# A change to a kernel

A Trainium2 kernel in raw Bass. Each change is traced through the code before it is run; then its result is given, and at the end why.

## The inputs

From the reference program:

~~~python
D_MODEL = 1024
BATCH = 1
SEQ = 1024
DEPTH = 1
CHUNK = 64
N_META = 16
Q_BLOCK = 128
NEG_INF = -1e30
RMS_EPS = 1e-6
ROPE_BASE = 10000.0
MLA_HEADS = 8
MLA_Q_LORA = 256
MLA_KV_LORA = 128
MLA_NOPE = 64
MLA_ROPE = 32
MLA_V = 64
DSA_HEADS = 8
DSA_HEAD_DIM = 64
IDX_HEADS = 8
IDX_DIM = 64
K_SEL_MAX = 256
REL_BUCKETS = 32
REL_MAX_DIST = 128
N_GROUPS = 4
EXPERTS_PER_GROUP = 8
N_EXPERTS = N_GROUPS * EXPERTS_PER_GROUP
TOP_K_EXPERTS = 2
D_EXPERT = 256
MOE_BLOCK = 128
IN_SPLITS = (
    MLA_Q_LORA,
    MLA_KV_LORA,
    MLA_ROPE,
    DSA_HEADS * DSA_HEAD_DIM,
    DSA_HEADS * DSA_HEAD_DIM,
    DSA_HEADS * DSA_HEAD_DIM,
    IDX_HEADS * IDX_DIM,
    IDX_DIM,
    IDX_HEADS,
    D_MODEL,
    D_MODEL,
)
IN_COLS = (MLA_Q_LORA + MLA_KV_LORA + MLA_ROPE + 3 * DSA_HEADS * DSA_HEAD_DIM
           + IDX_HEADS * IDX_DIM + IDX_DIM + IDX_HEADS + 2 * D_MODEL)
kernel_name = "hybrid_mla_dsa_hmoe_chunk_causal"
_drawn_inputs = setup_inputs
def setup_inputs(seed: int = 0) -> dict:
    key = jax.random.key(seed)
    ks = jax.random.split(key, 24)
    f32 = jnp.float32
    nrm = lambda k, shape, fan: jax.random.normal(k, shape, f32) * (fan ** -0.5)
    gain = lambda k, shape: 1.0 + 0.05 * jax.random.normal(k, shape, f32)
    H_A_OUT = MLA_HEADS * MLA_V
    H_B_OUT = DSA_HEADS * DSA_HEAD_DIM
    return {
        "x": jax.random.normal(ks[0], (BATCH, SEQ, D_MODEL), f32),
        "meta_tokens": jax.random.normal(ks[1], (N_META, D_MODEL), f32),
        "norm_mix_g": gain(ks[2], (DEPTH, D_MODEL)),
        "w_in": nrm(ks[3], (DEPTH, D_MODEL, IN_COLS), D_MODEL),
        "mla_cq_norm_g": gain(ks[4], (DEPTH, MLA_Q_LORA)),
        "mla_ckv_norm_g": gain(ks[5], (DEPTH, MLA_KV_LORA)),
        "w_mla_uq": nrm(ks[6], (DEPTH, MLA_Q_LORA, MLA_HEADS * (MLA_NOPE + MLA_ROPE)), MLA_Q_LORA),
        "w_mla_ukv": nrm(ks[7], (DEPTH, MLA_KV_LORA, MLA_HEADS * (MLA_NOPE + MLA_V)), MLA_KV_LORA),
        "w_branch_a": nrm(ks[8], (DEPTH, H_A_OUT, D_MODEL), H_A_OUT),
        "w_branch_b": nrm(ks[9], (DEPTH, H_B_OUT, D_MODEL), H_B_OUT),
        "w_out": nrm(ks[10], (DEPTH, D_MODEL, D_MODEL), D_MODEL),
        "rel_bias": 0.5 * jax.random.normal(ks[11], (REL_BUCKETS, DSA_HEADS), f32),
        "norm_ffn_g": gain(ks[12], (DEPTH, D_MODEL)),
        "w_router_group": nrm(ks[13], (DEPTH, D_MODEL, N_GROUPS), D_MODEL),
        "b_router_group": 0.01 * jax.random.normal(ks[14], (DEPTH, N_GROUPS), f32),
        "w_router_expert": nrm(ks[15], (DEPTH, D_MODEL, N_EXPERTS), D_MODEL),
        "b_router_expert": 0.01 * jax.random.normal(ks[16], (DEPTH, N_EXPERTS), f32),
        "w_exp_gate": nrm(ks[17], (DEPTH, N_EXPERTS, D_MODEL, D_EXPERT), D_MODEL),
        "w_exp_up": nrm(ks[18], (DEPTH, N_EXPERTS, D_MODEL, D_EXPERT), D_MODEL),
        "w_exp_down": nrm(ks[19], (DEPTH, N_EXPERTS, D_EXPERT, D_MODEL), D_EXPERT),
        "norm_final_g": gain(ks[20], (D_MODEL,)),
    }
def setup_inputs(seed=0):
    import zlib
    import numpy as np
    out = dict(_drawn_inputs(seed))
    spreads = {}
    factors = {'mla_cq_norm_g': 3.721,
     'mla_ckv_norm_g': 3.914,
     'b_router_group': 13.826,
     'b_router_expert': 13.754,
     'rel_bias': 3.605}
    for name, (base, spread) in spreads.items():
        noise = np.random.default_rng([zlib.crc32(name.encode()), seed]).standard_normal(out[name].shape)
        drawn = base * np.exp(spread * noise) if base else spread * noise
        out[name] = __import__('jax').numpy.asarray(drawn.astype(out[name].dtype))
    for name, factor in factors.items():
        out[name] = (out[name] * factor).astype(out[name].dtype)
    return out
~~~

## The kernel

This version passes the check below. Parts that the changes do not touch are left out, as marked.

~~~python
from contextlib import ExitStack
import numpy as np
import concourse.bass as bass
from concourse import mybir
ALU = mybir.AluOpType
ACT = mybir.ActivationFunctionType
AX = mybir.AxisListType
F32 = mybir.dt.float32
F32R = mybir.dt.float32r
BF16 = mybir.dt.bfloat16
I32 = mybir.dt.int32
P = 128
D = 1024
T = 1024
META = 16
L = META + T
KT = D // P
# ... lines 18 to 20 left out
QL, KVL, ROPE, NOPE, VD = 256, 128, 32, 64, 64
H = 8
# ... lines 23 to 26 left out
BUCKETS, MAXD = 32, 128
# ... lines 28 to 32 left out
REL = L + P
# ... lines 34 to 37 left out
def constants():
# ... lines 39 to 50 left out
    for at, table in ((K_COS, np.cos(ang)), (K_SIN, np.sin(ang))):
# ... lines 52 to 61 left out
    hot = np.zeros((BUCKETS, REL), np.float32)
    hot[bucket, np.arange(REL)] = 1.0
    return c, hot
def hybrid_layer(nc, a, out):
    ctx = ExitStack()
    with ctx:
        base = (nc.sbuf_base if isinstance(nc.sbuf_base, int) else nc.sbuf_base()) + 31 & ~31
        def at(name, shape, dt, off):
            return nc.alloc_sbuf_tensor_at(name, shape, dt, offset=base + off)
        in_use = []
        def sem(name):
            in_use.append(nc.alloc_semaphore(name=name))
            return in_use[-1]
        def recycle():
            with nc.Block() as blk:
                @blk.gpsimd
                def _(pool):
# ... lines 79 to 88 left out
        def dram(name, shape, dt):
            return nc.dram_tensor(name, shape, dt, kind="Internal").ap()
        ps = ctx.enter_context(nc.psum_tensor("ps", [P, 8, 512], F32))
# ... lines 92 to 97 stand in the diff
        xn2_d = dram("xn2_d", (T, D), F32)
        ys_d = dram("ys_d", (2 * T, D), F32)
# ... lines 100 to 106 left out
        R_H, R_Q, R_K, R_V = 12288, 12288 + 33280, 12288 + 33280 + 32768, 12288 + 2 * 33280 + 32768
        R_M = R_V + 18432
        R_S = R_M + 9472
        R_W = R_S + 18944
        R_X = R_W + 33280
# ... lines 112 to 144 left out
        KTa = at("KTa", [P, H, L], F32, R_K)
# ... lines 146 to 153 left out
        hot = at("hot", [BUCKETS, REL], F32, R_S + 12288)
        rb32 = at("rb32", [BUCKETS, H], F32, R_S + 16960)
        wiT = at("wiT", [P, L], F32, R_M)
        relf = at("relf", [H, REL], F32, R_M + 4160)
# ... lines 158 to 163 left out
        kw_raw, kw_rest = (at(nm, [P, KT, 72], dt, R_I + 41088) for nm, dt in (("kw_raw", F32), ("kw_rest", F32R)))
        kw_lead = at("kw_lead", [P, KT, 72], F32R, R_I + 41088 + 2304)
        g_raw, g_rest, g_lead = ([at(f"g_{nm}{k}", [P, KT, 256], dt, R_W + 16384 * k + off) for k in range(2)]
                                 for nm, dt, off in (("raw", F32, 0), ("rest", F32R, 0), ("lead", F32R, 8192)))
# ... lines 168 to 170 left out
        lr_raw, lr_rest = (at(nm, [P, KT, LR], dt, R_I + 12480) for nm, dt in (("lr_raw", F32), ("lr_rest", F32R)))
        lr_lead = at("lr_lead", [P, KT, LR], F32R, R_I + 12480 + 13312)
        cqT = at("cqT", [P, 2, T], F32, R_X)
        ckvT = at("ckvT", [P, L], F32, R_X + 8192)
        krT = at("krT", [P, L], F32, R_X + 12352)
        lrn = [at(f"lrn{k}", [P, LR], F32, R_X + 16512 + 1664 * k) for k in range(2)]
        rtmp = at("rtmp", [P, 4, H, 16], F32, R_OT)
# ... lines 178 to 184 stand in the diff
        KH = [at(f"KH{k}", [P, L], F32R, R_H + 16640 + 4160 * k) for k in range(2)]
        KL = [at(f"KL{k}", [P, L], F32R, R_H + 16640 + 8320 + 4160 * k) for k in range(2)]
# ... lines 187 to 195 left out
        scale_a = float((NOPE + ROPE) ** -0.5)
# ... lines 197 to 218 left out
        item_of = {item: q for q, item in enumerate(items)}
# ... lines 220 to 225 left out
        def chunks(w):
            edge = 0 if w <= 512 else w // 2 if w <= 1024 else (w - 512) // 2
            cuts = [0] + list(range(edge, w, 512)) * (edge > 0) + [w]
# ... lines 229 to 238 stand in the diff
            sem, ["s_kww", "s_kwh", "s_kwl", "s_wh", "s_wl", "s_lrw", "s_lrh", "s_lrl"])
        s_ij, s_ie, s_il, s_wp, s_wi, s_lg, s_re, s_sc = map(
            sem, ["s_ij", "s_ie", "s_il", "s_wp", "s_wi", "s_lg", "s_re", "s_sc"])
        s_gj, s_ge, s_tk, s_fl, s_uw = map(sem, ["s_gj", "s_ge", "s_tk", "s_fl", "s_uw"])
        s_gds = [sem(f"s_gd{k}") for k in range(4)]
        s_lsq, s_lv, s_lrs, s_lsc, s_lc, s_ln, s_kz = map(
            sem, ["s_lsq", "s_lv", "s_lrs", "s_lsc", "s_lc", "s_ln", "s_kz"])
        s_qp, s_qn, s_qc, s_qt, s_qea, s_qed, s_kv, s_kva, s_kvd, s_h0, s_h1 = map(
            sem, ["s_qp", "s_qn", "s_qc", "s_qt", "s_qea", "s_qed", "s_kv", "s_kva", "s_kvd", "s_h0", "s_h1"])
# ... lines 248 to 250 left out
        def search(dve, done, k, turns):
            per = nsel + 4
            with dve.Fori(0, turns) as it:
                dve.wait_ge(done, it * per + k)
                for i in range(first, NB):
                    count(dve, i, candf[:, i:i + 1], ALU.is_ge).then_inc(done, 1)
                dve.wait_ge(done, it * per + (k + nsel))
                dve.tensor_scalar(rej[:, first:NB], cnt[:, first:NB], KSEL - 0.5, bitf[:, 0:1],
                                  ALU.is_lt, ALU.mult).then_inc(done, 1)
                dve.wait_ge(done, it * per + (k + nsel + 1))
                dve.tensor_scalar(bitf[:, :], bitf[:, :], 0.5, None, ALU.mult).then_inc(done, 1)
                dve.wait_ge(done, it * per + (k + nsel + 2))
                dve.tensor_copy(biti[:, :], bitf[:, :]).then_inc(done, 1)
                dve.wait_ge(done, it * per + (k + nsel + 3))
                dve.scalar_tensor_tensor(cand[:, first:NB], cand[:, first:NB], biti[:, 0:1],
                                         rej[:, first:NB], ALU.bitwise_xor,
                                         ALU.bitwise_xor).then_inc(done, 1)
            k += turns * per
            dve.wait_ge(done, k)
            return k
        with block() as blk:
            @blk.sync
            def _(sp):
                def rows_in(b):
                    if b >= 4:
                        sp.wait_ge(s_xn, b - 3)
                    src = a["x"][0, P * b:P * (b + 1), :] if b < NB else a["meta_tokens"]
                    sp.dma_start(xb[b % 4][0:rows[b], :], src).then_inc(s_xs[b % 4], 16)
# ... lines 279 to 293 stand in the diff
                    rows_in(b)
                with nc.allow_non_contiguous_dma("index key weights, 288 bytes a row"):
                    sp.dma_start(kw_raw[:, :, :], w_in[:, :, C_KI:C_KI + 72]).then_inc(s_kww, 16)
                sp.dma_start(gcq[:, :], a["mla_cq_norm_g"][0].rearrange("(k p) -> p k", p=P),
# ... lines 298 to 305 stand in the diff
                for n, (kind, p, t, (lo, hi)) in enumerate(jobs):
# ... lines 307 to 313 left out
                    elif kind == "q":
                        dst, src = qb_d[2 * (p - 12) + t, :, lo - META:hi - META], src[:, 0:hi - lo]
                    elif kind == "k":
# ... lines 317 to 320 left out
                    if n == last_job[p]:
                        if p + 2 < NP:
                            piece_in(p + 2)
# ... lines 324 to 331 stand in the diff
                    r = rows[b]
                    pe.wait_ge(s_xn, b + 1)
                    for half in range(2):
                        n = 2 * b + half
                        if n >= 4:
                            pe.wait_ge(s_hl, n - 3)
                        for k in range(4):
                            c = P * (4 * half + k)
                            mm = pe.transpose(ps[:, n % 4, P * k:P * k + r], xn[b % 2][0:r, c:c + P],
                                              ident[0:r, 0:r])
                        mm.then_inc(s_tr, 1)
                def three(dst, x, y, k):
# ... lines 344 to 350 stand in the diff
                    if n >= 4:
                        pe.wait_ge(s_il, 2 * (n - 3))
                    if kind == "q":
                        pe.wait_ge(s_wl, p + 1)
                        rows_out, (lo, hi) = P, halves[part]
                        wl, wr_, c = g_lead[p], g_rest[p], slice(P * t, P * (t + 1))
                    else:
                        pe.wait_ge(s_kwl, 1)
                        rows_out, (lo, hi) = 72, thirds[part]
                        wl, wr_, c = kw_lead, kw_rest, slice(0, 72)
                    pe.wait_ge(s_hl, 18 if kind == "k" else 8 * (part + 1))
# ... lines 362 to 368 stand in the diff
                    if 0 in ks:
                        if n == first_job[p]:
                            pe.wait_ge(s_wl, p + 1)
# ... lines 372 to 377 left out
                    w_lead, w_rest = (w[p % 2] for w in (g_lead, g_rest))
                    for k in ks:
                        rows_h = (hHi[:, k, lo:hi], hLo[:, k, lo:hi])
                        if kind == "v":
                            mm = three(ps[0:hi - lo, bank, 0:256], rows_h, (w_lead[:, k, :], w_rest[:, k, :]), k)
                        else:
                            c = slice(P * t, P * (t + 1))
                            mm = three(ps[:, bank, 0:hi - lo], (w_lead[:, k, c], w_rest[:, k, c]), rows_h, k)
                    if KT - 1 in ks:
                        mm.then_inc(s_gj, 1)
                def latents(q, b):
# ... lines 389 to 391 left out
                    for k in range(KT):
# ... lines 393 to 395 left out
                def latent_rows(q, b):
                    r, bank = rows[b], item_bank(q)
                    pe.wait_ge(s_ge, q - 7)
                    pe.wait_ge(s_ln, b + 1)
# ... lines 400 to 420 stand in the diff
                    mm = pe.transpose(ps[:, 7, H * b:H * (b + 1)], wiT[64:72, cols[b]:cols[b] + P],
                                      ident[64:72, 64:72])
                mm.then_inc(s_wp, 1)
                for n, (i, h) in enumerate(steps):
# ... lines 425 to 427 left out
                    for part, keys in enumerate((KiHi, KiLo)):
                        for lo, hi in chunks(WID[i])[1]:
                            mm = pe.matmul(flat[:, o + lo:o + hi], Qi2[:, h, P * i:P * (i + 1)],
                                           keys[:, lo:hi], start=(part == 0), stop=(part == 1))
                    mm.then_inc(s_lg, 1)
                    if n % 2 == 1:
                        q, k = divmod(n // 2, KT)
                        job(q, q, [k])
                pe.wait_ge(s_re, NSTEP)
                for q in range(EARLY, NI):
                    kind, n = items[q]
                    if kind == "job":
                        job(q, n, range(KT))
                    elif kind == "lr":
# ... lines 442 to 444 left out
                def q_transposes(b):
# ... lines 446 to 449 left out
                    for h in range(H):
                        mm = pe.transpose(ps[0:QKD, 2 * (b % 2) + h // 4, P * (h % 4):P * (h % 4 + 1)],
# ... lines 452 to 458 stand in the diff
                    o = (4 + 2 * (b % 2)) * 512
                    for c, n in ((0, 512), (512, 256)):
                        for k in range(2):
                            mm = pe.matmul(flat[:, o + c:o + c + n], cqT[:, k, P * b:P * (b + 1)],
                                           wuq[:, k, c:c + n], start=(k == 0), stop=(k == 1))
                    mm.then_inc(s_qp, 1)
# ... lines 465 to 485 stand in the diff
                dve.wait_ge(s_qt, b + 1)
# ... lines 487 to 501 stand in the diff
            def _(act):
                def lead(p):
                    act.wait_ge(s_gws[p % 2], 16 * (p // 2 + 1))
                    if p >= 2:
                        act.wait_ge(s_wl, p - 1)
                    act.copy(g_lead[p % 2][:, :, :], g_raw[p % 2][:, :, :]).then_inc(s_wh, 1)
                def rows_lead(b):
                    r = rows[b]
                    for half in range(2):
                        n = 2 * b + half
                        act.wait_ge(s_tr, n + 1)
                        src = ps[:, n % 4, :].rearrange("p (k n) -> p k n", k=4)[:, :, 0:r]
                        act.copy(hHi[:, 4 * half:4 * half + 4, cols[b]:cols[b] + r], src).then_inc(s_hh, 1)
                def idx_out(n):
                    kind, p, t, part = idx_jobs[n]
                    act.wait_ge(s_ij, n + 1)
                    bank = ps[:, 4 + n % 4, :]
                    if kind == "q":
                        for u in range(2):
                            act.copy(Qi2[64 * u:64 * (u + 1), 4 * p + 2 * t + u, 512 * part:512 * (part + 1)],
                                     bank[64 * u:64 * (u + 1), :]).then_inc(s_ie, 1)
                    else:
                        lo, hi = thirds[part]
                        act.copy(wiT[64:72, lo:hi], bank[64:72, 0:hi - lo]).then_inc(s_wp, 1)
                        for u in range(2):
                            act.copy(KiHi[64 * u:64 * (u + 1), lo:hi], bank[0:64, 0:hi - lo]).then_inc(s_ie, 1)
                def job_out(q, n):
# ... lines 529 to 537 left out
                    elif kind == "k":
                        act.copy(dst, src).then_inc(s_ge, 1)
                    else:
                        act.copy(stage[n % 4][0:hi - lo, 0:256], ps[0:hi - lo, item_bank(q), 0:256]).then_inc(s_ge, 1)
                    if n == first_job[p] + 1 and 3 <= p < NP - 1:
                        lead(p + 1)
                def latents_out(q, b):
                    r = rows[b]
                    bank = ps[0:r, item_bank(q), :]
# ... lines 547 to 549 left out
                    act.copy(lrn[b % 2][0:r, :], bank[:, 0:LR]).then_inc(s_lsq, 1)
# ... lines 551 to 555 left out
                    else:
                        act.copy(ss[0:r, 2 * b:2 * b + 1], con[0:r, 0:1]).then_inc(s_lsq, 1)
# ... lines 558 to 562 left out
                def latent_rows_out(q, b):
                    r, bank = rows[b], ps[:, item_bank(q), :]
                    act.wait_ge(s_gj, q + 1)
                    if b < NB:
                        for k in range(2):
                            act.activation(cqT[:, k, P * b:P * (b + 1)], bank[:, P * k:P * (k + 1)], ACT.Copy,
                                           scale=gcq[:, k:k + 1]).then_inc(s_lc, 1)
                    act.activation(ckvT[:, cols[b]:cols[b] + r], bank[:, 256:256 + r], ACT.Copy,
                                   scale=gckv[:, 0:1]).then_inc(s_lc, 1)
                    act.copy(krT[NOPE:QKD, cols[b]:cols[b] + r], bank[NOPE:QKD, 384:384 + r]).then_inc(s_ge, 1)
                for b in range(9):
                    act.wait_ge(s_xs[b % 4], 16 * (b // 4 + 1))
                    if b:
# ... lines 576 to 605 stand in the diff
                act.wait_ge(s_sc, NSTEP)
                for q in range(EARLY, NI):
                    kind, n = items[q]
                    if kind == "job":
                        job_out(q, n)
                        if n == EARLY + 1:
                            act.wait_ge(s_lrw, 16)
                            act.copy(lr_lead[:, :, :], lr_raw[:, :, :]).then_inc(s_lrh, 1)
                    elif kind == "lr":
# ... lines 615 to 618 left out
                for k in range(2):
                    act.copy(KH[k][NOPE:QKD, :], krT[NOPE:QKD, :]).then_inc(s_h0, 1)
                for b in range(NB):
                    act.wait_ge(s_qt, b + 1)
                    src = ps[0:QKD, 2 * (b % 2), :].rearrange("p (h n) -> p h n", h=4)
                    act.mul(QTa[0:QKD, 0:4, P * b:P * (b + 1)], src, scale_a).then_inc(s_qea, 1)
# ... lines 625 to 638 stand in the diff
                def rest(p):
                    pool.wait_ge(s_wh, p + 1)
                    pool.tensor_tensor(g_rest[p % 2][:, :, :], g_raw[p % 2][:, :, :],
                                       g_lead[p % 2][:, :, :].bitcast(F32), ALU.subtract).then_inc(s_wl, 1)
# ... lines 643 to 648 left out
                def latents_norm(b):
                    r, x = rows[b], lrn[b % 2]
                    pool.wait_ge(s_lsq, 3 * (b + 1))
                    for k, n in enumerate((QL, KVL)):
# ... lines 653 to 677 left out
                pool.memset(nhalf[:, :], -0.5).then_inc(s_nh, 1)
                for k in range(2):
                    link(pool.memset(krx[k][:, 0:NOPE], 0.0))
                pool.wait_ge(s_nh, 1)
                for b in range(9):
                    r = rows[b]
                    pool.wait_ge(s_sq, b + 1)
                    pool.tensor_scalar(var[0:r, b:b + 1], ss[0:r, b:b + 1], 1.0 / D, EPS,
                                       ALU.mult, ALU.add).then_inc(s_var, 1)
# ... lines 687 to 701 stand in the diff
                at_job = {b: jobs[LATE + b][1] for b in range(9)}
                p = 5
                for b in range(9):
                    while p < NP and p <= at_job[b] + 1:
                        rest(p)
                        p += 1
                    latents_norm(b)
                while p < NP:
                    rest(p)
                    p += 1
            @blk.vector
            def _(dve):
                def rows_rest(b):
                    r = rows[b]
                    for half in range(2):
                        n = 2 * b + half
                        dve.wait_ge(s_hh, n + 1)
                        src = ps[:, n % 4, :].rearrange("p (k n) -> p k n", k=4)[:, :, 0:r]
# ... lines 720 to 725 stand in the diff
                    if b >= 2:
                        dve.wait_ge(s_tr, 2 * (b - 1))
# ... lines 728 to 735 stand in the diff
                dve.tensor_copy(dmaskb[:, :], con[:, K_DM:K_DM + 64]).then_inc(s_cb, 1)
                dve.tensor_copy(upperb[:, :], con[:, K_U:K_U + P]).then_inc(s_cb, 1)
                dve.memset(onesb[:, :], 1.0).then_inc(s_cb, 1)
                for n, (kind, p, t, part) in enumerate(idx_jobs):
                    bank = ps[:, 4 + n % 4, :]
                    dve.wait_ge(s_ie, 2 * (n + 1))
                    if kind == "q":
                        for u in range(2):
                            c, j = slice(512 * part, 512 * (part + 1)), 4 * p + 2 * t + u
                            lead = Qi2[64 * u:64 * (u + 1), j, c].bitcast(F32)
                            dve.tensor_tensor(Qi2[64 * (1 - u):64 * (2 - u), j, c],
                                              bank[64 * u:64 * (u + 1), :], lead, ALU.subtract).then_inc(s_il, 1)
                    else:
                        lo, hi = thirds[part]
# ... lines 750 to 755 stand in the diff
                dve.wait_ge(s_wi, 1)
# ... lines 757 to 762 stand in the diff
                        dve.tensor_scalar(dst, rt[n % 4][:, 0:WID[i]], w, None, ALU.mult).then_inc(s_sc, 1)
                    else:
# ... lines 765 to 768 left out
                for i in range(NB):
                    dve.memset(score[0:64, OFF[i + 1] - 64:OFF[i + 1]], NEG).then_inc(s_sc, 1)
# ... lines 771 to 777 stand in the diff
                dve.wait_ge(s_tk, k)
                dve.tensor_scalar(rej[:, first:NB], cnt[:, first:NB], KSEL - 0.5, -1.0, ALU.is_lt,
# ... lines 780 to 831 left out
                for k in range(2):
                    dve.tensor_tensor(KL[k][NOPE:QKD, :], krT[NOPE:QKD, :], KH[k][NOPE:QKD, :].bitcast(F32),
                                      ALU.subtract).then_inc(s_h1, 1)
                for b in range(NB):
# ... lines 836 to 839 left out
                    q = flat[:, o:o + H * QKD].rearrange("p (h c) -> p h c", h=H)
                    link(dve.tensor_copy(qtok[b % 2][:, :, 0:NOPE], q[:, :, 0:NOPE]))
                    c = cosv[:, b, :].unsqueeze(1).to_broadcast([P, H, 16])
                    s = sinv[:, b, :].unsqueeze(1).to_broadcast([P, H, 16])
# ... lines 844 to 849 left out
                        q_out(dve, b - 1)
# ... lines 851 to 863 stand in the diff
        VS = [at(f"VS{k}", [P, 9, 2 * VD], F32R, R_W + 16384 + 7168 + 4608 * k) for k in range(2)]
        px_lo = [at(f"px{i}", [P, P * (i + 2)], F32, R_W + 16384 + 512 * ((0, 2, 5, 9)[i])) for i in range(4)]
        px_hi = [[at(f"px{nm}{i}", [P, P * (i + 2)], F32, home + 512 * (0, 6, 13, 21)[i - 4]) for i in range(4, NB)]
                 for nm, home in (("a", R_S), ("b", R_H))]
# ... lines 868 to 871 left out
        otmp = [at(f"otmp{k}", [P, 4, VD], F32, R_S + 16384 + 1024 * k) for k in range(2)]
        OaT = at("OaT", [P, 4, T], F32, R_W)
# ... lines 874 to 881 left out
        def load_branch_weights(sp, piece, done):
            for br, name in enumerate(("w_branch_a", "w_branch_b")):
                sp.dma_start(wbr[piece % 2][:, br, :, :], a[name][0].rearrange("(k p) c -> p k c", p=P)
                             [:, :, 256 * piece:256 * (piece + 1)]).then_inc(done, 16)
        s_qr, s_kr, s_vd, s_tb = ([sem(f"s_{nm}{k}") for k in range(2)] for nm in ("qr", "kr", "vd", "tb"))
        s_wb = sem("s_wb")
# ... lines 888 to 929 left out
        (s_qk, s_mx, s_ml, s_ex, s_t, s_ld, s_rs, s_pv, s_ot, s_qa, s_rc, s_om, s_oe, s_z, s_vz, s_hl, s_hr, s_vl,
         s_vr) = map(sem, ["s_qk", "s_mx", "s_ml", "s_ex", "s_t", "s_ld", "s_rs", "s_pv", "s_ot", "s_qa", "s_rc",
                           "s_om", "s_oe", "s_z", "s_vz", "s_hs", "s_hr", "s_vl", "s_vr"])
        with block() as blk:
            @blk.sync
            def _(sp):
# ... lines 936 to 962 left out
            def _(pe):
                def qk(g):
# ... lines 965 to 977 left out
                    _, parts = chunks(w)
# ... lines 979 to 998 left out
                def turn(k):
# ... lines 1000 to 1015 left out
                    bank = bank_of(k)
# ... lines 1017 to 1046 left out
            def _(act):
# ... lines 1048 to 1060 left out
                for k in range(len(turns)):
                    kind, s, t = turns[k]
                    if kind == "p":
# ... lines 1064 to 1067 left out
                        act.copy(pH[n % RING][:, lo:512], bank_of(k)[:, lo:512]).then_inc(s_ld, 1)
                    elif kind == "o":
                        act.wait_ge(s_t, k + 1)
                        to, j = (ObT, s // 4 - 4) if sparse(s) else (OaT, s // 4)
                        act.copy(to[:, j, 512 * (s % 2):512 * (s % 2 + 1)], bank_of(k)).then_inc(s_oe, 1)
                    for before in pv_after[k]:
                        done = turns[before][1]
# ... lines 1075 to 1077 left out
                        if done >= 2:
                            act.wait_ge(s_t, turn_of[("q", done - 2, 0)] + 1)
                        act.copy(oT[done % 2][:, :], ps[:, 7, :]).then_inc(s_ot, 1)
# ... lines 1081 to 1083 left out
            def _(dve):
# ... lines 1085 to 1116 left out
                for k in range(len(turns)):
                    kind, s, t = turns[k]
                    if kind == "p":
# ... lines 1120 to 1127 left out
                        dve.tensor_tensor(pL[n % RING][:, lo:512], bank_of(k)[:, lo:512],
                                          pH[n % RING][:, lo:512].bitcast(F32), ALU.subtract).then_inc(s_rs, 1)
# ... lines 1130 to 1138 left out
            def _(pool):
# ... lines 1140 to 1150 left out
                def values(hh):
# ... lines 1152 to 1159 left out
                    pool.tensor_copy(to[:, 0:8, 0:VD], raw[:, 0:8, :]).then_inc(s_vl, 1)
                    pool.tensor_copy(to[0:META, 8, 0:VD], raw[0:META, 8, :]).then_inc(s_vl, 1)
                    pool.wait_ge(s_vl, 2 * (hh + 1))
                    pool.tensor_tensor(to[:, 0:8, VD:2 * VD], raw[:, 0:8, :], to[:, 0:8, 0:VD].bitcast(F32),
                                       ALU.subtract).then_inc(s_vr, 1)
                    pool.tensor_tensor(to[0:META, 8, VD:2 * VD], raw[0:META, 8, :], to[0:META, 8, 0:VD].bitcast(F32),
                                       ALU.subtract).then_inc(s_vr, 1)
                def queries(hh):
                    k = hh % 2
                    if hh < H:
                        pool.tensor_copy(q_lead[k][0:QKD, :], QTa[0:QKD, hh, :]).then_inc(s_hl, 1)
                        pool.wait_ge(s_hl, 2 * hh - 1)
                        pool.tensor_tensor(q_rest[k][0:QKD, :], QTa[0:QKD, hh, :], q_lead[k][0:QKD, :].bitcast(F32),
                                           ALU.subtract).then_inc(s_hr, 1)
                    else:
                        pool.wait_ge(s_qr[k], 32 * ((hh - H) // 2 + 1))
                        pool.tensor_copy(QS[k][:, :], QR[k][:, :]).then_inc(s_hl, 1)
                        pool.wait_ge(s_hl, 2 * hh - 1)
                        pool.tensor_tensor(QS[k][64:128, :], QR[k][64:128, :], QS[k][64:128, :].bitcast(F32),
                                           ALU.subtract).then_inc(s_hr, 1)
                        pool.wait_ge(s_hr, 2 * hh - 1)
                def keys(hh):
# ... lines 1182 to 1187 left out
                    pool.tensor_copy(KH[k][0:rows_k, :], raw).then_inc(s_hl, 1)
                    pool.wait_ge(s_hl, 2 * hh)
                    pool.tensor_tensor(KL[k][0:rows_k, :], raw, KH[k][0:rows_k, :].bitcast(F32),
                                       ALU.subtract).then_inc(s_hr, 1)
# ... lines 1192 to 1209 left out
        with block() as blk:
            @blk.gpsimd
            def _(pool):
# ... lines 1213 to 1218 left out
        s_ow, s_ol = sem("s_ow"), sem("s_ol")
        def wo_leading(act, n):
            half, lo, hi = wo_part[n]
            act.copy(wo_lead[n][:, :, :], wo[half][:, :, lo:hi]).then_inc(s_ow, 1)
        def wo_remainder(dve, n):
            half, lo, hi = wo_part[n]
            dve.wait_ge(s_ow, n + 1)
            dve.tensor_tensor(wo_rest[half][:, :, lo:hi], wo[half][:, :, lo:hi],
                              wo_lead[n][:, :, :].bitcast(F32), ALU.subtract).then_inc(s_ol, 1)
# ... lines 1228 to 1242 left out
        s_yh, s_yl = sem("s_yh"), sem("s_yl")
        x2 = [at(f"x2{k}", [P, D], F32, R_W + 4096 * k) for k in range(2)]
        x2T = [at(f"x2T{k}", [P, KT, P], F32, R_W + 8192 + 4096 * k) for k in range(2)]
        s_wo, s_gt, s_bp, s_y1, s_y2, s_y3, s_bw, s_bh, s_bl, s_oh, s_ol2 = map(
            sem, ["s_wo", "s_gt", "s_bp", "s_y1", "s_y2", "s_y3", "s_bw", "s_bh", "s_bl", "s_oh", "s_ol2"])
        s_gts = [s_gt, sem("s_gt1")]
        s_gf, s_wr, s_xr, s_op, s_h1, s_s2, s_v2, s_r2, s_x2, s_xo, s_t2, s_t2a, s_t2d, s_rp, s_rl, s_rb = map(
            sem, ["s_gf", "s_wr", "s_xr", "s_op", "s_h1", "s_s2", "s_v2", "s_r2", "s_x2", "s_xo", "s_t2",
                  "s_t2a", "s_t2d", "s_rp", "s_rl", "s_rb"])
        s_xrs, s_xos = [s_xr, sem("s_xr1")], [s_xo, sem("s_xo1")]
        JOBS = 16
        with block() as blk:
            @blk.sync
            def _(sp):
                for n in range(JOBS):
# ... lines 1258 to 1263 left out
                    if n == 1:
# ... lines 1265 to 1272 left out
                        sp.dma_start(rbias[:, 0:4], a["b_router_group"].to_broadcast([P, 4])).then_inc(s_rb, 16)
                        sp.dma_start(rbias[:, 4:36], a["b_router_expert"].to_broadcast([P, NE])).then_inc(s_rb, 16)
# ... lines 1275 to 1279 left out
                sp.dma_start(gffn[:, :], a["norm_ffn_g"].to_broadcast([P, D])).then_inc(s_gf, 16)
# ... lines 1281 to 1291 left out
            def _(pe):
# ... lines 1293 to 1356 left out
            def _(act):
# ... lines 1358 to 1364 left out
                def rows_lead(br, part, k):
                    c = slice(512 * part, 512 * (part + 1))
                    act.copy(o_lead[br][:, k:k + 2, c], (OaT, ObT)[br][:, k:k + 2, c]).then_inc(s_oh, 1)
# ... lines 1368 to 1404 left out
            def _(dve):
# ... lines 1406 to 1481 left out
            def _(pool):
# ... lines 1483 to 1517 left out
def moe_tables(nc, at, sem, block, ps, con, rl, upperb, onesb, R_H, wts):
# ... lines 1519 to 1546 left out
    over = t("r_over", NE, 7)
# ... lines 1548 to 1558 left out
    tokf, hi, emp, tok2 = (t(f"r_tok{k}", NBLK) for k in range(4))
# ... lines 1560 to 1571 left out
    with block() as blk:
        @blk.sync
        def _(sp):
# ... lines 1575 to 1578 left out
        def _(act):
# ... lines 1580 to 1584 left out
        def _(pe):
# ... lines 1586 to 1601 left out
        def _(dve):
# ... lines 1603 to 1742 left out
def experts(nc, a, at, sem, block, ps, flat, con, h1, nhalf, tabs, xn2_d, ys_d, out, R_H, R_K, ss, var, rstd,
# ... lines 1744 to 1754 left out
    wk = [at(f"wk{k}", [P, 1], F32, R_H + 896 + 32 * k) for k in range(2)]
# ... lines 1756 to 1762 left out
    S = {n: sem(n) for n in names}
    G = [sem(f"m_g{u}") for u in range(U)]
    ST = [S["m_st"], sem("m_st1")]
    with block() as blk:
        @blk.sync
        def _(sp):
# ... lines 1769 to 1783 left out
        def _(pool):
# ... lines 1785 to 1863 left out
        def _(pe):
# ... lines 1865 to 1882 left out
        def _(act):
            def lead(n, turn_n, u, part, first):
                if part == 0:
                    act.wait_ge(WG[u], turn_n * 32 + 32)
                if not first:
                    act.wait_ge(S["m_gp"], n * 4 + (part - 3))
                act.copy(w_lead[part][:, :, :, :], wgu[u][:, :, 2 * part:2 * part + 2, :]).then_inc(S["m_wl"], 1)
# ... lines 1890 to 1932 left out
        def _(dve):
            def rest(n, u, part):
                dve.wait_ge(S["m_wl"], n * 4 + (part + 1))
                dve.tensor_tensor(w_rest[u][:, :, 2 * part:2 * part + 2, :], wgu[u][:, :, 2 * part:2 * part + 2, :],
                                  w_lead[part][:, :, :, :].bitcast(F32), ALU.subtract).then_inc(S["m_wr"], 1)
# ... lines 1938 to 2008 left out
def overflow(nc, a, at, sem, block, ps, ident, xs, ye, xsT, sg, hm, hmT, tk, dk, wk, wts,
# ... lines 2010 to 2014 left out
    S = {n: sem(n) for n in names}
# ... lines 2016 to 2019 left out
    with block() as blk:
        @blk.sync
        def _(sp):
# ... lines 2023 to 2029 left out
        def _(pool):
# ... lines 2031 to 2050 left out
        def _(pe):
# ... lines 2052 to 2077 left out
        def _(act):
# ... lines 2079 to 2083 left out
        def _(dve):
# ... lines 2085 to 2101 left out
def final(nc, a, at, sem, block, h1, nhalf, ys_d, out, R_K, R_H, ss, var, rstd):
# ... lines 2103 to 2107 left out
    s_g, s_a1, s_a2, s_sq, s_v, s_r, s_o = map(sem, ["f_g", "f_a1", "f_a2", "f_sq", "f_v", "f_r", "f_o"])
    s_ls = [sem(f"f_l{b}") for b in range(NB)]
    s_sts = [sem(f"f_st{k}") for k in range(4)]
    with block() as blk:
        @blk.sync
        def _(sp):
# ... lines 2114 to 2121 left out
        def _(act):
# ... lines 2123 to 2132 left out
        def _(pool):
# ... lines 2134 to 2139 left out
        def _(dve):
# ... lines 2141 to 2159 left out
def kernel(**inputs):
# ... lines 2161 to 2163 left out
    con, hot = constants()
# ... lines 2165 to 2172 left out
~~~

## The check

Each version is built for the chip and then run in the instruction-level simulator with its race detector on. The run must end, and the outputs must be finite and agree with the reference within bounds. A version can fail by a data race, a semaphore race, a deadlock, NaN or inf, wrong values, a read of memory that it has not written, or a refusal by the build. The simulator fills memory that was never written with NaN and refuses most reads of bytes that still belong to an earlier tile.

## Change 1, to the kernel above

~~~diff
--- before.py
+++ after.py
@@ -92,6 +92,7 @@
         flat = ps[:, :, :].rearrange("p b n -> p (b n)")
         gates_d = dram("gates_d", (2 * KT, P, T), F32)
         rel_d = dram("rel_d", (H, P, REL), F32)
+        rel_s = dram("rel_s", (H, REL), F32)
         qb_d = dram("qb_d", (4, P, T), F32)
         kb_d = dram("kb_d", (4, P, L), F32)
         vb_d = dram("vb_d", (L, H * HD), F32)
@@ -178,7 +179,7 @@
         lrj = at("lrj", [P, QL], F32, R_OT + 2048)
         krx = [at(f"krx{k}", [P, 96], F32, R_OT + 3072 + 384 * k) for k in range(2)]
         wuq = at("wuq", [P, 2, H * QKD], F32, R_W)
-        wukv = at("wukv", [P, H * 128], F32, R_W + 6144)
+        wuk, wuv = (at(nm, [P, H * 64], F32, R_W + 6144 + off) for nm, off in (("wuk", 0), ("wuv", 2048)))
         qtok = [at(f"qtok{k}", [P, H, QKD], F32, R_W + 10240 + 3072 * k) for k in range(2)]
         q_lead = [at(f"q_lead{k}", [P, T], F32R, R_H + 4096 * k) for k in range(2)]
         q_rest = [at(f"q_rest{k}", [P, T], F32R, R_H + 8192 + 4096 * k) for k in range(2)]
@@ -229,10 +230,12 @@
             return (512 - edge) % 512, list(zip(cuts, cuts[1:]))
         def step_at(n):
             return (1024 * (n % 3) if n < WIDE else 1536 * (n % 2)) + chunks(WID[steps[n][0]])[0]
-        kv_jobs = [("k", h, n) for h in range(H) for n in range(3)] + [("v", t, 0) for t in range(9)]
+        kv_jobs = [("k", h, n) for h in range(0, H, 2) for n in range(3)] + [("v", t, 0) for t in range(9)]
+        def copies(u, n):
+            return sum(kind == "k" or m % 2 == u for m, (kind, _, _) in enumerate(kv_jobs[:n + 1]))
         (s_con, s_gain, s_gb, s_sq, s_nh, s_var, s_rstd, s_xn, s_tr, s_hh, s_hl, s_cb, s_rel, s_relp, s_relc,
-         s_reld) = map(sem, ["s_con", "s_gain", "s_gb", "s_sq", "s_nh", "s_var", "s_rstd", "s_xn", "s_tr", "s_hh",
-                             "s_hl", "s_cb", "s_rel", "s_relp", "s_relc", "s_reld"])
+         s_rels, s_reld) = map(sem, ["s_con", "s_gain", "s_gb", "s_sq", "s_nh", "s_var", "s_rstd", "s_xn", "s_tr", "s_hh",
+                             "s_hl", "s_cb", "s_rel", "s_relp", "s_relc", "s_rels", "s_reld"])
         s_xs = [sem(f"s_x{k}") for k in range(4)]
         s_gws = [sem(f"s_gw{k}") for k in range(2)]
         s_kww, s_kwh, s_kwl, s_wh, s_wl, s_lrw, s_lrh, s_lrl = map(
@@ -279,15 +282,15 @@
                 def piece_in(p):
                     c = piece_col[p]
                     sp.dma_start(g_raw[p % 2][:, :, :], w_in[:, :, c:c + 256]).then_inc(s_gws[p % 2], 16)
+                sp.dma_start(rb32[:, :], a["rel_bias"]).then_inc(s_rel, 16)
+                sp.dma_start(hot[:, :], a["hot"]).then_inc(s_rel, 16)
                 rows_in(0)
                 sp.dma_start(gmixb[:, :], a["norm_mix_g"].to_broadcast([P, D])).then_inc(s_gb, 16)
                 sp.dma_start(con[:, :], a["const"]).then_inc(s_con, 16)
                 rows_in(1)
                 rows_in(2)
+                rows_in(3)
                 piece_in(0)
-                rows_in(3)
-                sp.dma_start(rb32[:, :], a["rel_bias"]).then_inc(s_rel, 16)
-                sp.dma_start(hot[:, :], a["hot"]).then_inc(s_rel, 16)
                 rows_in(4)
                 piece_in(1)
                 for b in range(5, 9):
@@ -298,8 +301,6 @@
                              allow_slow_non_contiguous=True).then_inc(s_gain, 16)
                 sp.dma_start(gckv[:, :], a["mla_ckv_norm_g"][0].rearrange("(k p) -> p k", p=P),
                              allow_slow_non_contiguous=True).then_inc(s_gain, 16)
-                sp.wait_ge(s_relc, 1)
-                sp.dma_start(rel_d, relf[:, :].unsqueeze(1).to_broadcast([H, P, REL])).then_inc(s_reld, 16)
                 for p in range(2):
                     sp.wait_ge(s_ij, 6 + 2 * p)
                     piece_in(p + 2)
@@ -324,8 +325,10 @@
                         elif p == NP - 2:
                             sp.dma_start(wuq[:, :, :], a["w_mla_uq"][0].rearrange("(k p) c -> p k c", p=P)
                                          ).then_inc(s_uw, 16)
-                            sp.dma_start(wukv[:, :], a["w_mla_ukv"][0]).then_inc(s_uw, 16)
-                sp.wait_ge(s_reld, 16)
+                            ukv = a["w_mla_ukv"][0].rearrange("c (h n) -> c h n", h=H)
+                            for k, w in enumerate((wuk, wuv)):
+                                sp.dma_start(w[:, :].rearrange("p (h n) -> p h n", h=H),
+                                             ukv[:, :, 64 * k:64 * (k + 1)]).then_inc(s_uw, 16)
             @blk.tensor
             def _(pe):
                 def transposes(b):
@@ -344,7 +347,7 @@
                     pe.matmul(dst, x[0], y[0], start=(k == 0), stop=False)
                     pe.matmul(dst, x[0], y[1], start=False, stop=False)
                     return pe.matmul(dst, x[1], y[0], start=False, stop=(k == KT - 1))
-                def idx_job(n):
+                def idx_job(n, rows_between):
                     kind, p, t, part = idx_jobs[n]
                     if n < 3:
                         pe.wait_ge(s_relc, 1)
@@ -362,7 +365,10 @@
                     for k in range(KT):
                         mm = three(ps[0:rows_out, 4 + n % 4, 0:hi - lo], (wl[:, k, c], wr_[:, k, c]),
                                    (hHi[:, k, lo:hi], hLo[:, k, lo:hi]), k)
-                    mm.then_inc(s_ij, 1)
+                        if k == KT - 1:
+                            mm.then_inc(s_ij, 1)
+                        if k in rows_between:
+                            transposes(rows_between[k])
                 def job(q, n, ks):
                     kind, p, t, (lo, hi) = jobs[n]
                     bank = item_bank(q)
@@ -400,21 +406,16 @@
                     for k in range(0 if b < NB else 2, 3):
                         pe.transpose(ps[:, bank, P * k:P * k + r], lrn[b % 2][0:r, P * k:P * (k + 1)], ident[0:r, 0:r])
                     pe.transpose(ps[0:96, bank, 384:384 + r], krx[b % 2][0:r, :], ident[0:r, 0:r]).then_inc(s_gj, 1)
+                pe.wait_ge(s_rel, 32)
+                for c in range(0, REL, 512):
+                    n = min(512, REL - c)
+                    pe.matmul(flat[0:H, 4 * 512 + c:4 * 512 + c + n], rb32[:, :], hot[:, c:c + n],
+                              start=True, stop=True).then_inc(s_relp, 1)
                 pe.wait_ge(s_con, 16)
                 for b in range(4):
                     transposes(b)
-                    if b == 2:
-                        pe.wait_ge(s_rel, 32)
-                        for c in range(0, REL, 512):
-                            n = min(512, REL - c)
-                            pe.matmul(flat[0:H, 4 * 512 + c:4 * 512 + c + n], rb32[:, :], hot[:, c:c + n],
-                                      start=True, stop=True).then_inc(s_relp, 1)
                 for n in range(len(idx_jobs)):
-                    idx_job(n)
-                    if n < 4:
-                        transposes(4 + n)
-                    if n == 3:
-                        transposes(8)
+                    idx_job(n, {3: 4 + 2 * n, 7: 5 + 2 * n} if n < 2 else {3: 8} if n == 2 else {})
                 pe.wait_ge(s_il, 22)
                 pe.wait_ge(s_wp, 3)
                 for b in range(NB):
@@ -452,7 +453,7 @@
                                           qtok[b % 2][:, h, :], ident)
                     mm.then_inc(s_qt, 1)
                 pe.wait_ge(s_ge, NI)
-                pe.wait_ge(s_uw, 32)
+                pe.wait_ge(s_uw, 48)
                 for b in range(NB):
                     if b >= 2:
                         pe.wait_ge(s_qn, b - 1)
@@ -465,21 +466,18 @@
                     if b >= 1:
                         q_transposes(b - 1)
                 q_transposes(NB - 1)
-                wk = wukv[:, :].rearrange("p (h c) -> p h c", h=H)
                 for n, (kind, i, part) in enumerate(kv_jobs):
                     if n >= 4:
-                        if n % 2 == 0:
-                            pe.wait_ge(s_kva, n // 2 - 1)
-                        else:
-                            pe.wait_ge(s_kvd, n // 2 - 1)
+                        pe.wait_ge(s_kva, copies(0, n - 4))
+                        pe.wait_ge(s_kvd, copies(1, n - 4))
                     bank = ps[:, 4 + n % 4, :]
                     if kind == "k":
                         lo, hi = THIRD[part]
-                        mm = pe.matmul(bank[0:NOPE, 0:hi - lo], wk[:, i, 0:NOPE], ckvT[:, lo:hi],
+                        mm = pe.matmul(bank[:, 0:hi - lo], wuk[:, 64 * i:64 * (i + 2)], ckvT[:, lo:hi],
                                        start=True, stop=True)
                     else:
                         r = min(P, L - P * i)
-                        mm = pe.matmul(bank[0:r, :], ckvT[:, P * i:P * i + r], wk[:, :, NOPE:NOPE + VD],
+                        mm = pe.matmul(bank[0:r, :], ckvT[:, P * i:P * i + r], wuv[:, :],
                                        start=True, stop=True)
                     mm.then_inc(s_kv, 1)
             def q_out(dve, b):
@@ -487,15 +485,13 @@
                 src = ps[0:QKD, 2 * (b % 2) + 1, :].rearrange("p (h n) -> p h n", h=4)
                 dve.tensor_scalar(QTa[0:QKD, 4:8, P * b:P * (b + 1)], src, scale_a, None,
                                   ALU.mult).then_inc(s_qed, 1)
-            def kv_copy(eng, n, done):
+            def kv_copy(copy, u, n, done):
                 kind, i, part = kv_jobs[n]
-                eng.wait_ge(s_kv, n + 1)
                 bank = ps[:, 4 + n % 4, :]
-                copy = eng.copy if n % 2 == 0 else eng.tensor_copy
                 if kind == "k":
                     lo, hi = THIRD[part]
-                    copy(KTa[0:NOPE, i, lo:hi], bank[0:NOPE, 0:hi - lo]).then_inc(done, 1)
-                else:
+                    copy(KTa[0:NOPE, i + u, lo:hi], bank[NOPE * u:NOPE * (u + 1), 0:hi - lo]).then_inc(done, 1)
+                elif n % 2 == u:
                     r = min(P, L - P * i)
                     copy(Va[0:r, i, :], bank[0:r, :]).then_inc(done, 1)
             @blk.scalar
@@ -576,30 +572,33 @@
                         act.wait_ge(s_sq, b)
                     act.activation(sqj[0:rows[b], :], xb[b % 4][0:rows[b], :], ACT.Square,
                                    accum_out=ss[0:rows[b], b:b + 1]).then_inc(s_sq, 1)
-                    if b >= 1:
-                        rows_lead(b - 1)
-                    if b == 2:
-                        lead(0)
-                    if b == 3:
+                    if b == 0:
                         act.wait_ge(s_relp, 3)
                         act.copy(relf[:, :], flat[0:H, 4 * 512:4 * 512 + REL]).then_inc(s_relc, 1)
-                    if b == 5:
+                        act.wait_ge(s_relc, 1)
+                        act.dma_start(rel_s, relf[:, :]).then_inc(s_rels, 16)
+                    else:
+                        rows_lead(b - 1)
+                    if b == 3:
+                        lead(0)
+                    if b == 6:
                         lead(1)
                 rows_lead(8)
                 act.wait_ge(s_kww, 16)
                 act.copy(kw_lead[:, :, :], kw_raw[:, :, :]).then_inc(s_kwh, 1)
                 for n in range(len(idx_jobs)):
                     idx_out(n)
-                    if n == 7:
-                        lead(2)
-                    if n == 9:
-                        lead(3)
+                lead(2)
+                act.wait_ge(s_rels, 16)
+                act.dma_start(rel_d, rel_s.unsqueeze(1).to_broadcast([H, P, REL])).then_inc(s_reld, 16)
                 for n, (i, h) in enumerate(steps):
                     act.wait_ge(s_lg, n + 1)
                     if n >= 4:
                         act.wait_ge(s_sc, n - 3)
                     o = step_at(n)
                     act.activation(rt[n % 4][:, 0:WID[i]], flat[:, o:o + WID[i]], ACT.Relu).then_inc(s_re, 1)
+                    if n == 12:
+                        lead(3)
                     if n % 16 == 15:
                         job_out(n // 16, n // 16)
                 act.wait_ge(s_gain, 32)
@@ -625,14 +624,14 @@
                 act.wait_ge(s_fl, DONE_FL)
                 for k in range(4):
                     act.wait_ge(s_gds[k], 16 * len(range(k, len(jobs), 4)))
-                for n in range(0, len(kv_jobs), 2):
-                    kv_copy(act, n, s_kva)
-                    if n == 4:
+                for n in range(len(kv_jobs)):
+                    act.wait_ge(s_kv, n + 1)
+                    kv_copy(act.copy, 0, n, s_kva)
+                    if n == 2:
                         act.wait_ge(s_qea, NB)
                         act.copy(q_lead[0][0:QKD, :], QTa[0:QKD, 0, :]).then_inc(s_h0, 1)
-                    if n == 8:
-                        act.wait_ge(s_kva, 2)
-                        act.wait_ge(s_kvd, 1)
+                    if n == 4:
+                        act.wait_ge(s_kva, 3)
                         act.copy(KH[0][0:NOPE, :], KTa[0:NOPE, 0, :]).then_inc(s_h0, 1)
             @blk.gpsimd
             def _(pool):
@@ -687,15 +686,10 @@
                     pool.wait_ge(s_var, b + 1)
                     pool.tensor_tensor(rstd[0:r, b:b + 1], var[0:r, b:b + 1], nhalf[0:r, b:b + 1],
                                        ALU.pow).then_inc(s_rstd, 1)
-                    if b == 3:
-                        rest(0)
-                    if b == 6:
-                        rest(1)
                 pool.wait_ge(s_kwh, 1)
                 pool.tensor_tensor(kw_rest[:, :, :], kw_raw[:, :, :], kw_lead[:, :, :].bitcast(F32),
                                    ALU.subtract).then_inc(s_kwl, 1)
-                for p in range(2, 5):
-                    rest(p)
+                rest(4)
                 pool.wait_ge(s_lrh, 1)
                 pool.tensor_tensor(lr_rest[:, :, :], lr_raw[:, :, :], lr_lead[:, :, :].bitcast(F32),
                                    ALU.subtract).then_inc(s_lrl, 1)
@@ -720,6 +714,10 @@
                         own = (slice(4 * half, 4 * half + 4), slice(cols[b], cols[b] + r))
                         dve.tensor_tensor(hLo[:, own[0], own[1]], src, hHi[:, own[0], own[1]].bitcast(F32),
                                           ALU.subtract).then_inc(s_hl, 1)
+                def rest(p):
+                    dve.wait_ge(s_wh, p + 1)
+                    dve.tensor_tensor(g_rest[p % 2][:, :, :], g_raw[p % 2][:, :, :],
+                                      g_lead[p % 2][:, :, :].bitcast(F32), ALU.subtract).then_inc(s_wl, 1)
                 dve.wait_ge(s_gb, 16)
                 for b in range(9):
                     dve.wait_ge(s_rstd, b + 1)
@@ -728,8 +726,12 @@
                     r = rows[b]
                     dve.scalar_tensor_tensor(xn[b % 2][0:r, :], xb[b % 4][0:r, :], rstd[0:r, b:b + 1],
                                              gmixb[0:r, :], ALU.mult, ALU.mult).then_inc(s_xn, 1)
+                    if b == 7:
+                        rest(1)
                     if b >= 1:
                         rows_rest(b - 1)
+                    if b == 4:
+                        rest(0)
                 rows_rest(8)
                 dve.wait_ge(s_con, 16)
                 dve.tensor_copy(identb[:, :], ident).then_inc(s_cb, 1)
@@ -750,6 +752,7 @@
                         for u in range(2):
                             dve.tensor_tensor(KiLo[64 * u:64 * (u + 1), lo:hi], bank[0:64, 0:hi - lo],
                                               KiHi[0:64, lo:hi].bitcast(F32), ALU.subtract).then_inc(s_il, 1)
+                rest(2)
                 dve.wait_ge(s_wp, 4)
                 dve.tensor_scalar(wi[:, :], ps[:, 7, 0:H * NB], float(H ** -0.5 * HD ** -0.5), None,
                                   ALU.mult).then_inc(s_wi, 1)
@@ -757,6 +760,8 @@
                 dve.wait_ge(s_relc, 1)
                 for n, (i, h) in enumerate(steps):
                     dve.wait_ge(s_re, n + 1)
+                    if n == 16:
+                        rest(3)
                     dst = score[:, OFF[i]:OFF[i + 1]]
                     w = wi[:, H * i + h:H * i + h + 1]
                     if h == 0:
@@ -771,7 +776,7 @@
                 dve.memset(bitf[:, :], float(1 << 30)).then_inc(s_tk, 1)
                 dve.memset(biti[:, :], 1 << 30).then_inc(s_tk, 1)
                 dve.wait_ge(s_sc, NSTEP + NB)
-                dve.wait_ge(s_reld, 16)
+                dve.wait_ge(s_rels, 16)
                 for i in range(first, NB):
                     count(dve, i, 0.0, ALU.is_ge).then_inc(s_tk, 1)
                 k = 2 + nsel
@@ -851,13 +856,14 @@
                 q_out(dve, NB - 1)
                 for k in range(4):
                     dve.wait_ge(s_gds[k], 16 * len(range(k, len(jobs), 4)))
-                for n in range(1, len(kv_jobs), 2):
-                    kv_copy(dve, n, s_kvd)
-                    if n == 7:
+                for n in range(len(kv_jobs)):
+                    dve.wait_ge(s_kv, n + 1)
+                    kv_copy(dve.tensor_copy, 1, n, s_kvd)
+                    if n == 4:
                         dve.wait_ge(s_h0, 3)
                         dve.tensor_tensor(q_rest[0][0:QKD, :], QTa[0:QKD, 0, :], q_lead[0][0:QKD, :].bitcast(F32),
                                           ALU.subtract).then_inc(s_h1, 1)
-                    if n == 13:
+                    if n == 7:
                         dve.wait_ge(s_h0, 4)
                         dve.tensor_tensor(KL[0][0:NOPE, :], KTa[0:NOPE, 0, :], KH[0][0:NOPE, :].bitcast(F32),
                                           ALU.subtract).then_inc(s_h1, 1)
~~~

### Trace

1. Hunks in order.
 - A DRAM tensor `rel_s` (8 x 1168) is added.
 - `wukv` becomes `wuk` and `wuv`.
 - `kv_jobs` takes heads in pairs, and `copies` and `s_rels` appear.
 - SP loads `rb32`/`hot` first. `rows_in(3)` precedes `piece_in(0)`. Its `rel_d` store goes, and so does its final `s_reld` wait. The ukv load becomes two DMAs.
 - PE takes the rel matmuls first (banks 4 to 6), and row transposes go inside index jobs 0 to 2. `s_uw` is awaited at 48, and the kv matmuls and waits change.
 - ACT copies `relf` at b=0, stores `rel_s`, later stores `rel_d`. `lead(0..3)` move. ACT and DVE both walk every kv job.
 - Pool keeps `rest(4)` and later; DVE takes `rest(0..3)`. DVE's wait on `s_reld` becomes one on `s_rels`.

2. Rel matmuls. PE waits `s_rel` 32, and both loads are at the head of SP's queue. The three matmuls fill columns 0:512, 512:1024 and 1024:1168 from bank 4. ACT at b=0 waits `s_relp` 3 and copies `relf`. Index jobs 0 to 2 write banks 4 to 6 only after `pe.wait_ge(s_relc, 1)`. Nothing here needs a later event, so there is no cycle.

3. Can the new interleaving deadlock? Index job 0 needs `s_hl` 8 and `s_wl` 1.
 - DVE at b=4 does `rows_rest(3)`, making `s_hl` 8, then `rest(0)`, which needs `s_wh` 1 from ACT's `lead(0)` at b=3. PE has already done transposes 0 to 3.
 - Inside job 0, `transposes(4)` needs `s_xn` 5, issued at b=4. `transposes(5)` needs `s_xn` 6 and `s_hl` 8. At b=5 the DVE row operation needs `s_tr` 8, already reached.
 - Inside job 1, `transposes(6)` needs `s_xn` 7 and `s_hl` 9, then 10. DVE at b=5 runs `rows_rest(4)` after `s_hh` 10, which ACT gives after `s_tr` 10. `transposes(7)` needs `s_xn` 8 and `s_hl` 12, given at b=7 and b=6.
 - At b=7 DVE stops at `rest(1)` for `s_wh` 2. ACT reaches `lead(1)` at b=6 after `rows_lead(5)`, needing `s_tr` 12, which job 0 gives.
 - Job 2, presumably the first with p=1, then gets `s_wl` 2. Its `transposes(8)` needs `s_xn` 9 (row operation 8, `s_tr` 14) and `s_hl` 14 from `rows_rest(6)`.
 
 The chain advances to the end.

4. Do the interleaved transposes disturb the open accumulation? They write `ps[:, n % 4, ...]`, banks 0 to 3. The open group is in `4 + n % 4`. The Trainium skill's PSUM page confines the clearing to the bank written, so the sums survive.

5. Weight pieces 2 and 3. `piece_in(2)` follows `s_ij` 6 and `piece_in(3)` follows `s_ij` 8. ACT's `lead(2)` comes after all `idx_out`, waiting `s_wl` 1. DVE's `rest(2)` precedes the step loop, so a first job of piece 2 gets `s_wl` 3. `lead(3)` follows ACT step 12. DVE's `rest(3)` follows its wait for `s_re` 17, and step 16 on ACT follows `lead(3)`. PE needs no `s_wl` 4 for step 16's logits, so there is no ring.

6. Two engines now increment `s_wl`. Could Pool's fifth increment stand in for DVE's fourth? `rest(4)` waits `s_wh` 5. ACT's `lead(4)` is issued from `job_out` under `n == first_job[p] + 1 and 3 <= p`, so after a PE job of piece 3, which waited `s_wl` 4. The fifth cannot precede the fourth.

7. ukv. `wuk` takes R_W+6144 to 8192 and `wuv` takes 8192 to 10240, where `qtok` starts. Three DMAs give `s_uw` 48, which PE awaits. The source view 128 x 8 x 64 splits each head's 128 columns into 64 and 64. Each run is 256 bytes with a contiguous last dimension. The key-weight load of 288-byte rows carries `allow_non_contiguous_dma`, and this one carries no such wrapper. Whether the builder objects cannot be decided: the router-bias loads with 16-byte runs show no wrapper, and the Trainium skill treats short runs as a speed matter.

8. kv counts. There are 12 k jobs and 9 v jobs. At n=4, `copies(0,0)` = `copies(1,0)` = 1. At n=16, `copies(0,12)` = 13 and `copies(1,12)` = 12, matching job 12 going to ACT alone. At n=20, `copies(0,16)` = 15 and `copies(1,16)` = 14. ACT's increments are 12 for k plus v jobs 12, 14, 16, the same 15. Each bank is free before its next use.

9. ACT and DVE read one bank together in k jobs. ACT reads partitions 0 to 63, DVE 64 to 127, by `bank[NOPE * u:NOPE * (u + 1), ...]`. The Trainium skill's PSUM page counts collisions per bank and 32-partition quadrant, and these quadrants are disjoint. The write to `KTa[0:NOPE, i + u, ...]` from partitions 64 up shifts whole quadrants, start 64 to start 0, on one PSUM input.

10. Head 0's splits. ACT copies `KH[0]` after `s_kva` 3, which are jobs 0 to 2, all parts of head 0. `s_h0` counts 2 for the rope rows, 3 after `q_lead` and 4 after `KH`. DVE's waits at 3 and 4 agree, and ACT does not wait on DVE there.

11. `relf` lifetime. `act.dma_start(rel_s, relf[:, :])` increments `s_rels`. DVE waits `s_rels` 16 before its counting starts, where it formerly waited `s_reld`. The only DMA reading `relf` is now that one, so reuse of its bytes is covered. ACT also waits `s_rels` 16 before reading `rel_s`, so the DRAM hop is ordered.

12. `rel_d` lifetime. The write is `act.dma_start(rel_d, rel_s.unsqueeze(1).to_broadcast([H, P, REL])).then_inc(s_reld, 16)`, 8 x 128 x 4672 bytes, about 4.8 MB. Who waits for it? Before the change there were two waits: `sp.wait_ge(s_reld, 16)` at SP's end and DVE's. The diff deletes the first and turns the second into `s_rels`. No printed line waits on `s_reld` any more. ACT's later waits (`s_gds`, `s_fl`, `s_qea`, `s_kv`) concern other work. `s_rels` 16 precedes the store and says nothing of its completion.

13. Does anything else order it? `rel_d` is the table for a later phase, whose `s_tb` loads are in lines left out. The Trainium skill's DMA page states that only the full completion count shows that data has landed, and that the same engine or queue orders no dependent DMA. A barrier of engines at the end of the block would show that ACT issued the store, not that it finished. A left-out line of the next block could hold a wait on `s_reld`. The earlier code did not need one, since its own block waited twice.

14. Weighing. The handover of pieces, the interleaving and the kv counts close. The short-run ukv load is a lesser doubt about the build. The standing fault is `rel_d`: a DRAM write whose completion no printed line awaits, read by a later load. Its timing would probably be harmless, because the store starts long before the block ends, but a race detector goes by ordering. The forecast is a data race on `rel_d`, held back only by the possibility of an unseen wait at its consumer.

Verdict before the run: it fails with a data race (chance of passing: 36 in 100).

### Result

The version failed with a data race.

~~~text
RaceCondition: Single-core race (core 0)
READ(rel_d) without proper synchronization with prior op WRITE(rel_d) that updates s_reld to 16, but this READ only waited on s_reld >= 0. Both are SDMA packets (numbered per (queue, engine) ring, over the whole run, in the order their producers registered them): prior is packets on HWDGE queue of Activation (qActDynamicHW) engines 0,1,2,3,4,5,6,7 (#1 on engine 0); current is packets on HWDGE queue of SP (qSPDynamicHW) engines 0,1,2,3,4,5,6,7,8,9,10,11,12,13,14,15 (#110 on engine 0): different DMA queues, and nothing but a waited semaphore orders packets across queues. Remedy: wait the earlier [cut]
Prior Instruction I-3359 : ACT DMACopy wait:S[s_rels]>=16 out=[dt.float32@rel_d_set:[[1168, 1024], [1, 1], [1, 1168]]] in=[dt.float32@rel_s_set:[[1168, 8], [0, 128], [1, 1168]]] queue=qActDynamicHW mode=Copy oob_is_err=True cce_op=AluOpType.bypass single_packet=False ant_dge_precooked=False  update:S[s_reld]+=16
Current Instruction I-4889 :  SP DMACopy out=[dt.float32@tb0_4875_set:[[1040, 128], [1, 1040]]] in=[dt.float32@rel_d_set+127:[[1167, 128], [1, 1040]]] queue=qSPDynamicHW mode=Copy oob_is_err=True cce_op=AluOpType.bypass single_packet=False ant_dge_precooked=True  update:S[s_tb0]+=16
~~~

## Trying a fix

Step 12 found this: I-3359 is ACT's `rel_d` store, updating `s_reld` to 16. I-4889 is an SP load of `tb0` from `rel_d` that updates `s_tb0` and had waited only for `s_reld >= 0`. The repair restores SP's final wait; the message's remedy is cut.

~~~diff
--- before.py
+++ after.py
@@ -330,4 +330,5 @@
                                 sp.dma_start(w[:, :].rearrange("p (h n) -> p h n", h=H),
                                              ukv[:, :, 64 * k:64 * (k + 1)]).then_inc(s_uw, 16)
+                sp.wait_ge(s_reld, 16)
             @blk.tensor
             def _(pe):
~~~

SP, which issues the racing load, now reaches the later block only after `s_reld` is 16. The single store gives exactly 16. No work of SP follows the wait in its block, and ACT's store needs only `s_rels`, so no ring closes. No bytes or counts move. The remaining risk is a second fault in a later phase, hidden because the run stopped at I-4889; the kv and `s_wl` counts hold on paper. Chance of passing: 88 in 100.

The patched version passed the check.

The run confirms that the restored wait removes the race and that no second fault was hidden behind it; the patched version was not run on a chip. The patch cures the fault and keeps the two-hop store. It gives up SP's freedom to end its block while that store is in flight. "ACT's store needs only `s_rels`" is false: in ACT's program it also follows every `idx_out` and `lead(2)`. No other printed place needs mending.

## Why change 1 failed

The deciding rule is the one the message states: nothing but a waited semaphore orders packets across queues, and here writer and reader sit on two HWDGE queues. The Trainium skill's DMA page adds that only the full completion increment shows that data has landed. Putting both DMAs on one queue would not order the read after the write either. In the original kernel SP's own block-end wait protected the read; whether DVE's wait also did depends on block-end ordering that is not printed.

A chip lacks the ordering too, so the hazard is real there. The store is issued before the whole step loop, but an early issue does not show completion, so stale bytes are possible; how often they would occur was not measured.

The trace in hindsight. The forecast was right, and step 12 decided it. Step 7's 16 bytes holds for the group bias alone: the 32 expert biases make a run of 128 bytes. Recounted and holding: 8 x 128 x 4672 bytes is 4,784,128, and `copies(0,16)` = 15 with `copies(1,16)` = 14.

Step 13 rested on a left-out consumer, and the message settles that no wait on the store stood before it. Step 14's view that timing would probably be harmless is a guess, not run. Step 3's "presumably the first with p=1" also rests on left-out `idx_jobs`; the patched version's pass shows that the handover does not deadlock.

Step 7's doubt about the ukv load is settled, since the program was built and reached the simulator. The patched version keeps the same load and passes.

To carry over. When a store is split into two hops and its waits are edited, list every wait on the old semaphore and check that the final hop's completion is still awaited before its reader. A wait on the first hop's semaphore says nothing of the second.
